# A change to a kernel

A Trainium2 kernel in raw Bass. Each change is traced through the code before it is run; then its result is given, and at the end why.

## The inputs

From the reference program:

~~~python
D_MODEL = 1024
BATCH = 1
SEQ = 512
DEPTH = 2
CHUNK = 64
N_META = 16
N_HEADS = 8
N_KV_HEADS = 2
HEAD_DIM = 128
KV_GROUP = N_HEADS // N_KV_HEADS
ATTN_WIDTH = N_HEADS * HEAD_DIM
IDX_HEADS = 8
IDX_DIM = 64
TOPK_MAX = 256
Q_BLOCK = 64
ROPE_THETA = 10000.0
RNN_WIDTH = D_MODEL
RNN_BLOCKS = 8
RNN_BLOCK_DIM = RNN_WIDTH // RNN_BLOCKS
RNN_CONV = 4
LRU_C = 8.0
CONV_WIDTH = D_MODEL
CONV_KERNEL = 31
D_FF = -(-8 * D_MODEL // (3 * 256)) * 256
N_BRANCH = 3
NORM_EPS = 1e-6
IN_SPLITS = (
    N_HEADS * HEAD_DIM,
    N_KV_HEADS * HEAD_DIM,
    N_KV_HEADS * HEAD_DIM,
    IDX_HEADS * IDX_DIM,
    IDX_DIM,
    IDX_HEADS,
    RNN_WIDTH,
    RNN_WIDTH,
    2 * CONV_WIDTH,
    N_BRANCH * D_MODEL,
)
IN_WIDTH = sum(IN_SPLITS)
DEPTH_2 = 1
GRID_W = 64
HEAD_DIM_2 = 64
ATTN_W = N_HEADS * HEAD_DIM_2
NA_WIN_H = 8
NA_WIN_W = 16
SSM_W = 512
SSM_GROUP = 16
SSM_GROUPS = SSM_W // SSM_GROUP
SSM_STATE = 64
N_DIR = 2
DT_MIN = 1e-3
DT_MAX = 1e-1
LAMBDA_RE_MAX = -1e-4
def setup_inputs(seed=0):
    out = dict(first_inputs(seed))
    for name, value in second_inputs(seed + 1).items():
        if name != "x":
            out[name + "_2"] = value
    return out
def setup_inputs(seed=0):
    import zlib
    import numpy as np
    out = dict(_drawn_inputs(seed))
    spreads = {}
    factors = {'mix_norm_g': 4.162,
     'q_norm_g': 8.0,
     'k_norm_g': 8.0,
     'rnn_ba': 8.0,
     'rnn_bx': 8.0,
     'conv_dw_b': 4.627,
     'conv_ln_g': 7.586,
     'conv_ln_b': 8.0,
     'ffn_norm_g': 4.947,
     'ffn1_norm_2': 4.015,
     'mix_norm_2': 6.203,
     'na_rpb_2': 64.0,
     'ssm_lam_re_2': 64.0,
     'ssm_lam_im_2': 38.976,
     'ssm_log_dt_2': 41.424,
     'ssm_b_re_2': 55.72,
     'ssm_b_im_2': 55.424,
     'ssm_c_re_2': 55.44,
     'ssm_c_im_2': 55.184,
     'ssm_glu_b_2': 200.0,
     'ffn2_norm_2': 15.692,
     'ple_norm_2': 200.0,
     'ple_w_gate_2': 29.28,
     'p_2': 7.408,
     'ple_w_proj_2': 7.397}
    for name, (base, spread) in spreads.items():
        noise = np.random.default_rng([zlib.crc32(name.encode()), seed]).standard_normal(out[name].shape)
        drawn = base * np.exp(spread * noise) if base else spread * noise
        out[name] = __import__('jax').numpy.asarray(drawn.astype(out[name].dtype))
    for name, factor in factors.items():
        out[name] = (out[name] * factor).astype(out[name].dtype)
    return out
~~~

## The kernel

This version passes the check below. Parts that the changes do not touch are left out, as marked.

~~~python
from contextlib import ExitStack
import numpy as np
import concourse.bass as bass
from concourse import mybir
F32 = mybir.dt.float32
F32R = mybir.dt.float32r
ALU = mybir.AluOpType
ACT = mybir.ActivationFunctionType
AX = mybir.AxisListType
P = 128
D = 1024
KD = D // P
DEPTH = 2
META = 16
SEQ = 512
# ... lines 16 to 19 left out
KV = 2
HD = 128
IXH = 8
# ... lines 23 to 25 left out
CONV = 4
DW = 31
NQT = SEQ // P
# ... lines 29 to 43 left out
NC = SEQ // SC
# ... lines 45 to 47 left out
QT = [NQT + 1, NQT]
# ... lines 49 to 65 left out
        self.b0, self.used, self.tiles, self.per, self.only = block, tuple(used), tiles, per, only
# ... lines 67 to 81 left out
PHASES += [("up2", 2 * KF, 1), ("down2", 8, 3), ("sin2", 4, 1), ("qkv2", 12, 1), ("glu2", 4, 1), ("mg_ssm2", 16, 1, 0),
           ("att2", 4, 0, 1), *ATT_MERGE, ("out2", 8, 1), ("up3", 2 * KF, 1), ("down3", 8, 3), *PLE]
def plan():
    at, block, used = {}, 0, [0, 0, 0]
# ... lines 86 to 98 left out
LAYER_COLS = [("mix_g", 8), ("q_g", 1), ("k_g", 1), ("cw", CONV * 8), ("cb", 8), ("ba", 8), ("bx", 8), ("lam", 8),
# ... lines 100 to 102 left out
    at, n = {}, 0
# ... lines 104 to 108 left out
        at[name] = n
        n += w
    return at, n
def build(nc, A_w, A_par, A_h, A_rope, A_gate, A_natab, A_namask, A_ssm, A_chunk, A_p, A_ident, A_out):
    AT, NBLK = plan()
    SRC = places(AT, NBLK)
    COL, NPAR = columns()
    ROW = T1 * 4
    with ExitStack() as ctx:
        sems = {}
        def sem(name):
            if name not in sems:
                sems[name] = ctx.enter_context(nc.semaphore(name))
            return sems[name]
# ... lines 123 to 147 left out
        def at(name, shape, off, dt=F32):
            n = 4
            for s in shape[1:]:
                n *= s
            assert ARENA + off + n <= END, (name, ARENA + off + n - END)
            return nc.alloc_sbuf_tensor_at(name, shape, dt, offset=ARENA + off), off + (n + 31) // 32 * 32
        o = 0
        q, o = at("q", [P, HEADS, T1], o)
        k, o = at("k", [P, KV, T1], o)
        v, o = at("v", [P, 5, KV * HD], o)
        mask, o = at("mask", [P, NQT, T1], o)
        wi, o = at("wi", [P, NQT, IXH], o)
        merged, end_merged = at("merged", [P, KD, T1], o)
        vT, o1 = at("vT", [P, KV, T1], o)
        rnn_w, o1 = at("rnn_w", [P, 2, 8, P], o1)
        assert o1 <= end_merged
        bhi, o = at("bhi", [P, KD, T1], end_merged, F32R)
        blo, o = at("blo", [P, KD, T1], o, F32R)
        area1 = o
        qi, o = at("qi", [P, 4, T1], o)
        ki, o = at("ki", [P, T1], o)
        rope, area2 = at("rope", [P, 4, T1], o)
        cu, _ = at("cu", [P, KD, T1], area1)
        ghi, _ = at("ghi", [P, KD, T1], area1, F32R)
        cgate, _ = at("cgate", [P, KD, T1], 0)
        glo, _ = at("glo", [P, KD, T1], 0, F32R)
        o = area2
        rx, o = at("rx", [P, T1 + CONV - 1], o)
        ru, o = at("ru", [P, T1], o)
        rr, o = at("rr", [P, T1], o)
        ri, o = at("ri", [P, T1], o)
        rt, o = at("rt", [P, T1], o)
        ra, o = at("ra", [P, T1], o)
        rb, o = at("rb", [P, T1], o)
        rh, o = at("rh", [P, T1], o)
        rg, o = at("rg", [P, T1], o)
        o = area2
        tsq, o = at("tsq", [P, 2, T1], o)
        tqg, o = at("tqg", [P, 2, T1], o)
        tsw, o = at("tsw", [P, 2, T1], o)
# ... lines 188 to 194 stand in the diff
        csq, _ = at("csq", [P, 2, T1], o)
        pts, o = at("pts", [P, 5, P], o)
        cx, o = at("cx", [P, 2, T1 + DW - 1], o)
        sg, o = at("sg", [P, T1], o)
        mt, o = at("mt", [P, T1], o)
        mx, o = at("mx", [P, 4], o)
        nmx, o = at("nmx", [P, 4], o)
        rsum, o = at("rsum", [P, 4], o)
        rrs, o = at("rrs", [P, 4], o)
        cstat, _ = at("cstat", [P, 3, T1], area2)
        o = area2
        fsq, o = at("fsq", [P, 2, T1], o)
        facc, o = at("facc", [P, T1], o)
        ftmp, o = at("ftmp", [P, 2, T1], o)
        fstd, o = at("fstd", [P, T1], o)
        frs, o = at("frs", [P, T1], o)
        o = 0
        ahi, o = at("ahi", [P, KF, T1], o, F32R)
        alo, o = at("alo", [P, KF, T1], o, F32R)
        fsl_place = o
        fsl, o = at("fsl", [P, T1], o)
        fpr, o = at("fpr", [P, T1], o)
        S = SEQ
        o = 0
        attn_hi, o = at("attn_hi", [P, 4, S], o, F32R)
        attn_lo, o = at("attn_lo", [P, 4, S], o, F32R)
        place_of_z = o
        zhi, o = at("zhi", [P, 4, S], o, F32R)
        zlo, o = at("zlo", [P, 4, S], o, F32R)
        place_of_u = o
        uin, o = at("uin", [P, 4, S], o)
        yv, o = at("yv", [P, 4, S], o)
        place_of_q = o
        q2, o = at("q2", [P, 4, S], o)
        k2, o = at("k2", [P, 4, S], o)
        v2, base2 = at("v2", [P, 4, S], o)
        w1s, o = at("w1s", [P, 8, 2, P], 0)
        ap_, o = at("ap_", [P, 2, 8, 4, 32], o)
        assert o <= place_of_z
        st_, o = at("st_", [P, 2, 8, NC + 1], place_of_z)
        w8, o = at("w8", [P, 8, NC], o)
        bb, o = at("bb", [P, 2, 8, 32], o)
        assert o <= place_of_u
        o = base2
        smp, o = at("smp", [P, 3, 32], o)
        sbc, o = at("sbc", [P, 4, 8, 32], o)
        spw, o = at("spw", [P, 20, 32], o)
        lc_r, o = at("lc_r", [P, 32, 5], o)
        lc_i, o = at("lc_i", [P, 32, 5], o)
        lb_r, o = at("lb_r", [P, 32, 4], o)
        lb_i, o = at("lb_i", [P, 32, 4], o)
        chk, o = at("chk", [P, NC], o)
        place_of_reps = o
        reps, o = at("reps", [P, 2, 8, 4, 32], o)
        zz, _ = at("zz", [P, 2, 8, NC], place_of_reps)
        cp_, o = at("cp_", [P, 2, 8, 5, 32], o)
        tm_, o = at("tm_", [P, 4, P], o)
        us, o = at("us", [P, 2, 4, NC], o)
        cs_, o = at("cs_", [P, 2, 8, NC], o)
        m4, o = at("m4", [P, 8, NC], o)
        merged2, o = at("merged2", [P, KD, S], base2)
        natab, o = at("natab", [P, HEADS, NAR, GW], o)
        namask, o = at("namask", [P, GW], o)
        sm2, o = at("sm2", [P, 3, S], place_of_u)
# ... lines 259 to 265 stand in the diff
        mlo, _ = at("mlo", [P, KD, S], place_of_u, F32R)
        o = 0
        psg, o = at("psg", [P, 2, S], o)
        pmt, o = at("pmt", [P, S], o)
        pin, o = at("pin", [P, 2, S], fsl_place)
        plo, o = at("plo", [P, 2, S], fsl_place, F32R)
        phi, o = at("phi", [P, 2, S], o, F32R)
        assert o <= area2
        o = 6 * ROW
        yout, o = at("yout", [P, KD, S], o)
        acc = [ctx.enter_context(nc.psum_tensor(f"acc{i}", [P, 2, 512], F32)) for i in range(2)]
        aux = [ctx.enter_context(nc.psum_tensor(f"aux{i}", [P, 2, 512], F32)) for i in range(2)]
        evac = [sem("acc0_evacuated"), sem("acc1_evacuated")]
        pe_block = sem("pe_block_done")
        def halves(ap2, T):
            return ap2.rearrange("p (a b) -> p a b", a=2)
        def accv(s, T):
            return halves(acc[s][:, 0, :], T) if T == 512 else acc[s][:, :, 0:T // 2]
        def col(name, layer=None, j=0, n=1):
            c = COL[(name, layer)] if layer is not None else COL[name]
            return par[:, c + j:c + j + n]
        def h_ready(eng, phase):
            n = phase.tiles
            for i in (n - 2, n - 1):
                eng.wait_ge(evac[phase.slot(i)], phase.nth(i) + 1)
        def hview(T):
            return h[:, :, T1 - T:T1]
        NORMS = ["mix0", "ffn0", "mix1", "ffn1", "ffn2_1", "mix2", "ffn2_2", "ple2", "final"]
        NORM_G = [("mix_g", 0), ("ffn_g", 0), ("mix_g", 1), ("ffn_g", 1), ("ffn1_g", None), ("mix2_g", None),
                  ("ffn2_g", None), ("ple_g", None), ("final_g", None)]
        NORM_AFTER = [None, "out0", "down0", "out1", "down1", "down2", "out2", "down3", "ple2"]
        NORM_T = [T1] * 3 + [SEQ] * 6
        block = ctx.enter_context(nc.Block())
        @block.sync
        def _(sp):
            for b in range(NBLK):
# ... lines 302 to 309 left out
        def _(pool):
            pool.wait_ge(sem("consts_set"), 3)
            def split(b, r, n):
# ... lines 313 to 319 left out
                pool.tensor_tensor(lo, w, hi.bitcast(F32), ALU.subtract).then_inc(sem("w_split"), 1)
# ... lines 321 to 325 left out
        def _(pe):
# ... lines 327 to 341 left out
            def tile(ph, i, rhs, T, nk=KD, m=0, step=0, each=None):
                s = ph.slot(i)
                n = ph.nth(i) + m * (step // 2)
                if ph.nth(i):
                    pe.wait_ge(evac[s], n)
                for c in range(ph.per):
                    b = ph.block(i) + c
                    pe.wait_ge(sem("w_split"), b + 1 + m * (step * ph.per))
                    k0, kk = cuts(nk, ph.per)[c]
                    if each is None:
                        products(s, b % 2, k0, kk, rhs, T, c == 0, c == ph.per - 1).then_inc(pe_block, 1)
                        continue
                    ready, base = each
                    for j in range(kk):
                        pe.wait_ge(sem(ready), base + k0 + j + 1)
                        p = products(s, b % 2, k0 + j, 1, rhs, T, c == 0 and j == 0, c == ph.per - 1 and j == kk - 1, w0=j)
                    p.then_inc(pe_block, 1)
# ... lines 359 to 369 left out
            def R(hi, lo, T, o=0):
                return lambda j: (hi[:, j, o:o + T], lo[:, j, o:o + T])
# ... lines 372 to 378 left out
            def ffn(i, up, down, T):
                sumsq(i)
                for j in range(2):
                    tile(AT[up], j, R(nhi, nlo, T), T, each=("norm_lo", i * KD) if j == 0 else None)
                with pe.Fori(1, KF) as m:
                    for j in range(2):
                        tile(AT[up], j, R(nhi, nlo, T), T, m=m, step=2)
                for j in range(2):
                    tile(AT[down], j, R(ahi, alo, T), T, nk=KF, each=("ff_lo", FFI[up] * KF + 1) if j == 0 else None)
                with pe.Fori(1, KD // 2) as m:
                    for j in range(2):
                        tile(AT[down], j, R(ahi, alo, T), T, nk=KF, m=m, step=2)
            def proj(l):
                qk, rhs = AT[f"qk{l}"], R(nhi, nlo, T1)
                T, mine = LT[l], R(nhi, nlo, LT[l], LO[l])
# ... lines 394 to 401 left out
                for e in range(10):
                    tile(qk, e, mine if e < 8 else rhs, T if e < 8 else T1,
                         each=("norm_lo", 2 * l * KD) if e == 0 else None)
# ... lines 405 to 422 left out
                for i in range(NQT):
# ... lines 424 to 426 left out
            def index(l):
                pe.wait_ge(sem("qi_done"), 5 * (l + 1))
                pe.wait_ge(sem("wi_copied"), l + 1)
                for i in range(NQT):
                    W = META + P * (i + 1)
                    for hh in range(IXH):
                        it = (l * NQT + i) * IXH + hh
                        if it >= 2:
                            pe.wait_ge(sem("ix_relu"), it - 1)
# ... lines 436 to 441 left out
            def rnn(l):
                ph, rhs = AT[f"rnn{l}"], R(nhi, nlo, T1)
                T, mine = LT[l], R(nhi, nlo, LT[l], LO[l])
                def gates(n):
                    it = l * 8 + n
                    pe.wait_ge(sem("rnn_conv"), 4 * (it + 1))
                    if n == 0:
                        pe.wait_ge(sem("rnn_w_loaded"), 16 * (l + 1))
                        pe.wait_ge(sem("ix_relu"), (l + 1) * NQT * IXH)
# ... lines 451 to 463 left out
            def ln_mean(l):
                for n in range(KD):
# ... lines 466 to 468 left out
                    W = LT[l] // 2
# ... lines 470 to 473 left out
            def ln_square(l):
                for n in range(KD):
                    pe.wait_ge(sem("cv_square"), l * 8 + n + 1)
                    W = LT[l] // 2
# ... lines 478 to 481 left out
            def mix(l):
# ... lines 483 to 486 left out
                def shape(i):
                    return (P, META + i * P, META + (i + 1) * P) if i < NQT else (META, 0, META)
# ... lines 489 to 500 left out
                def turn(j):
                    hh, i = items[j]
                    r, _, W = shape(i)
# ... lines 504 to 510 left out
                def values(j):
                    hh, i = items[j]
                    r, _, W = shape(i)
# ... lines 514 to 518 left out
                    for c, w in ps:
                        out = acc[s][:, 0, i * P:(i + 1) * P] if i < NQT else acc[s][:, 1, 0:META]
# ... lines 521 to 523 left out
                def merge_part(j):
# ... lines 525 to 530 left out
                    rhs = R(bhi, blo, T, o) if i else R(nhi, nlo, T, o)
# ... lines 532 to 555 left out
            def neighbours():
                items = [(hh, i) for hh in range(HEADS) for i in range(NQT)]
# ... lines 558 to 573 left out
                def merge_part(j):
                    i, a, z, end = NA_PARTS[j % NQT]
                    t = 2 * (j // NQT) + i
# ... lines 577 to 582 left out
                    rhs = R(zhi, zlo, S) if i else R(nhi, nlo, S)
# ... lines 584 to 604 left out
            def ssm():
                qkv = lambda i: tile(AT["qkv2"], i, R(nhi, nlo, S), S)
# ... lines 607 to 650 left out
            for l in range(DEPTH):
# ... lines 652 to 654 left out
                for n in range(16):
                    tile(AT[f"conv{l}"], n, R(nhi, nlo, T1), T1)
                rnn(l)
                mix(l)
                T, mine, branch = LT[l], R(nhi, nlo, LT[l], LO[l]), R(bhi, blo, LT[l], LO[l])
                ph = AT[f"mg_att{l}"]
                tile(ph, 0, mine, T)
                tile(ph, 1, branch, T, each=("br_lo", (l * 3 + 1) * KD))
                with pe.Fori(1, KD) as m:
                    tile(ph, 0, mine, T, m=m, step=2)
                    tile(ph, 1, branch, T, m=m, step=2)
                for n in range(KD):
                    if n == GATES_TO_MEAN:
                        ln_mean(l)
                    if n == GATES_TO_SQUARE:
                        ln_square(l)
                    tile(AT[f"conv_gate{l}"], n, mine, T)
                for n in range(KD):
                    tile(AT[f"conv_out{l}"], n, branch, T, each=("br_lo", (l * 3 + 2) * KD) if n == 0 else None)
                merges = R(ghi, glo, T, LO[l])
                for j in range(2):
                    tile(AT[f"out{l}"], j, merges, T, each=("mg_lo", l * KD) if j == 0 else None)
                with pe.Fori(1, KD // 2) as m:
                    for j in range(2):
                        tile(AT[f"out{l}"], j, merges, T, m=m, step=2)
                ffn(2 * l + 1, f"up{l}", f"down{l}", LT[l])
            ffn(4, "up2", "down2", SEQ)
            sumsq(5)
            for i in range(4):
                tile(AT["sin2"], i, R(nhi, nlo, S), S, each=("norm_lo", 5 * KD) if i == 0 else None)
            ssm()
            turn_v2()
            pe.wait_ge(sem("y_lo"), 4)
            for i in range(4):
                tile(AT["glu2"], i, R(zhi, zlo, S), S, nk=4)
            neighbours()
            for i in range(4):
                tile(AT[f"att_gate{2 * i}"], 0, R(nhi, nlo, S), S)
                b = AT[f"att_products{i}"].b0
                pe.wait_ge(sem("w_split"), b + 1)
                if i == 0:
                    pe.wait_ge(evac[1], AT["att2"].nth(3) + 1)
                    pe.wait_ge(sem("na_pt"), HEADS * NQT)
                if i >= 2:
                    pe.wait_ge(sem("att_product"), 2 * (i - 1))
                for e in range(2):
# ... lines 701 to 708 stand in the diff
            sumsq(7)
            pe.wait_ge(sem("p_lo"), 2)
            for half in range(2):
                b = AT[f"ple_products{half}"].b0
                pe.wait_ge(sem("w_split"), b + 1)
                if half:
                    pe.wait_ge(sem("ple_product"), 4)
                for e in (2, 3, 0, 1):
                    if (half, e) == (0, 0):
                        pe.wait_ge(sem("norm_std"), 8)
                    m = short(e, b % 2, 2 * e, 2, R(phi, plo, S))
                m.then_inc(pe_block, 1)
                for i in range(5) if half == 0 else range(5, KD):
                    tile(AT[f"ple_gate{i}"], 0, R(nhi, nlo, S), S, each=("norm_lo", 7 * KD) if i == 0 else None)
            sumsq(8)
        @block.scalar
        def _(act):
            def block_done(b):
                act.wait_ge(pe_block, b)
            def norm(i):
                T = NORM_T[i]
                if i == 0:
                    act.wait_ge(sem("h_loaded"), 16)
                    for j in range(KD):
                        if j >= 2:
                            act.wait_ge(sem("norm_added"), j - 1)
                        act.activation(fsq[:, j % 2, :], h[:, j, :], ACT.Square).then_inc(sem("norm_square"), 1)
                act.wait_ge(sem("norm_summed"), i + 1)
                act.activation(halves(fstd[:, 0:T], T), aux[0][:, :, 0:T // 2], ACT.Sqrt, bias=EPS, scale=1.0 / D)\
                   .then_inc(sem("norm_std"), 1)
                if i == 8:
                    return
                for j in range(KD):
                    act.wait_ge(sem("norm_scaled"), i * KD + j + 1)
                    act.activation(nhi[:, j, 0:T], ftmp[:, j % 2, 0:T], ACT.Copy).then_inc(sem("norm_hi"), 1)
            def ffn(i, up, T):
# ... lines 745 to 747 left out
                with act.Fori(0, KF) as m:
# ... lines 749 to 759 left out
            def squares(i, ph):
                with act.Fori(0, KD // 2) as m:
# ... lines 762 to 766 left out
            def proj(l):
# ... lines 768 to 797 left out
                for e in range(5):
# ... lines 799 to 808 left out
                    else:
                        act.activation(halves(x[0:64], T1), a[0:64], ACT.Copy)
                        act.activation(halves(x[64:128], T1), a[0:64], ACT.Copy)
                        act.activation(halves(wbuf[:, :], T1), a[64:96], ACT.Copy, scale=IXH ** -0.5 * IXD ** -0.5)\
# ... lines 813 to 828 left out
                act.activation(wi[:, :, :], aux[0][:, 1, 0:NQT * 32].rearrange("p (a b) -> p a b", a=NQT)[:, :, 0:IXH],
                               ACT.Copy).then_inc(sem("wi_copied"), 1)
            def index(l):
                for i in range(NQT):
                    W = META + P * (i + 1)
                    for hh in range(IXH):
                        it = (l * NQT + i) * IXH + hh
# ... lines 836 to 839 left out
                        act.activation(tsq[:, hh % 2, 0:W], src, ACT.Relu).then_inc(sem("ix_relu"), 1)
            def rnn(l):
# ... lines 842 to 866 left out
                act.wait_ge(sem("rnn_pad"), l + 1)
                for n in range(8):
# ... lines 869 to 873 left out
                    act.activation(halves(rx[:, CONV - 1:], T1), accv(sx, T1), ACT.Copy).then_inc(evac[sx], 1)
# ... lines 875 to 894 left out
            def mg_att(l):
                ph, T, o = AT[f"mg_att{l}"], LT[l], LO[l]
                with act.Fori(0, KD) as m:
# ... lines 898 to 947 left out
            def mix(l):
# ... lines 949 to 951 left out
                def heads_out(hh):
                    s = ph.slot(hh)
                    m = act.activation(q[:, hh, META:], acc[s][:, 0, :], ACT.Copy)
                    if QT[l] > NQT:
                        m = act.activation(q[:, hh, 0:META], acc[s][:, 1, 0:META], ACT.Copy)
                    m.then_inc(evac[s], 1)
                def exps(j):
                    b = j % 3
                    r, W = (P, META + (items[j][1] + 1) * P) if items[j][1] < NQT else (META, META)
# ... lines 961 to 963 left out
                def turned(j):
# ... lines 965 to 968 left out
                    if i < NQT:
# ... lines 970 to 975 left out
                def share(j):
                    b = j % 3
                    r, W = (P, META + (items[j][1] + 1) * P) if items[j][1] < NQT else (META, META)
# ... lines 979 to 1001 left out
            def neighbours():
                items = [(hh, i) for hh in range(HEADS) for i in range(NQT)]
# ... lines 1004 to 1117 left out
                        block_done(ph.block(3) + 1)
                    act.activation(zhi[:, i], yv[:, i], ACT.Copy).then_inc(sem("z_hi"), 1)
            def square_of(n):
                act.wait_ge(sem("ple_added"), n + 1)
                act.wait_ge(sem("norm_added"), n + 8 * KD)
                act.activation(fsq[:, 0], h[:, n], ACT.Square).then_inc(sem("norm_square"), 1)
            act.dma_start(h[:, :, :], A_h).then_inc(sem("h_loaded"), 16)
            act.dma_start(par[:, :], A_par).then_inc(sem("par_loaded"), 16)
            act.dma_start(ident[:, :], A_ident).then_inc(sem("ident_loaded"), 16)
            for l in range(DEPTH):
                norm(2 * l)
                act.wait_ge(sem("norm_lo"), (2 * l + 1) * KD)
                act.dma_start(rope[:, :, :], A_rope.rearrange("a p n -> p a n")).then_inc(sem("rope_loaded"), 16)
                act.dma_start(rnn_w[:, :, :, :].rearrange("p a b c -> p a (b c)"), A_gate[l].rearrange("a p n -> p a n"))\
                   .then_inc(sem("rnn_w_loaded"), 16)
                proj(l)
                index(l)
                if l == 0:
                    act.wait_ge(sem("lam_abs"), 1)
                    act.activation(prep[:, 1, :], prep[:, 0, :], ACT.Exp, scale=-1.0).then_inc(sem("lam_exp"), 1)
                conv_gates(l)
                act.wait_ge(sem("spc_done"), 1)
                rnn(l)
                mix(l)
                att_split(l)
                mg_att(l)
                squares(2 * l + 1, AT[f"out{l}"])
                ffn(2 * l + 1, f"up{l}", LT[l])
            ffn(4, "up2", SEQ)
            norm(5)
            act.wait_ge(sem("norm_lo"), 6 * KD)
            ssm_parameters()
            ph = AT["sin2"]
            for i in range(4):
                block_done(ph.block(i) + 1)
                act.activation(halves(uin[:, i], S), accv(ph.slot(i), S), ACT.Copy).then_inc(evac[ph.slot(i)], 1)
# ... lines 1154 to 1168 stand in the diff
            for n in range(KD):
                block_done(AT[f"ple_gate{n}"].b0 + 1)
                if n >= 2:
                    act.wait_ge(sem("ple_product"), n - 1)
                act.activation(halves(psg[:, n % 2], S), accv(n % 2, S), ACT.Sigmoid).then_inc(evac[n % 2], 1)
                if n:
                    square_of(n - 1)
            square_of(KD - 1)
            norm(8)
        @block.vector
        def _(dve):
            def block_done(b):
                dve.wait_ge(pe_block, b)
            chain = [0]
            def then(ins):
                chain[0] += 1
                ins.then_inc(sem("dve_step"), 1)
                dve.wait_ge(sem("dve_step"), chain[0])
            def norm(i):
                T = NORM_T[i]
                name, l = NORM_G[i]
                if i == 0:
                    then(dve.memset(facc[:, :], 0.0))
                    for j in range(KD):
                        dve.wait_ge(sem("norm_square"), j + 1)
                        if j:
                            dve.wait_ge(sem("norm_added"), j)
                        dve.tensor_tensor(facc[:, :], facc[:, :], fsq[:, j % 2], ALU.add).then_inc(sem("norm_added"), 1)
                    dve.wait_ge(sem("par_loaded"), 16)
                dve.wait_ge(sem("norm_std"), i + 1)
                then(dve.reciprocal(frs[:, 0:T], fstd[:, 0:T]))
                for j in range(KD):
                    if i < 8:
                        if j >= 2:
                            dve.wait_ge(sem("norm_lo"), i * KD + j - 1)
                        dve.scalar_tensor_tensor(ftmp[:, j % 2, 0:T], hview(T)[:, j], col(name, l, j), frs[:, 0:T],
                                                 ALU.mult, ALU.mult).then_inc(sem("norm_scaled"), 1)
                        dve.wait_ge(sem("norm_hi"), i * KD + j + 1)
                        dve.tensor_tensor(nlo[:, j, 0:T], ftmp[:, j % 2, 0:T], nhi[:, j, 0:T].bitcast(F32), ALU.subtract)\
# ... lines 1208 to 1211 left out
            def ffn(i, up, down, T, scale):
                norm(i)
                ph, f = AT[up], FFI[up]
                with dve.Fori(0, KF) as m:
# ... lines 1216 to 1221 left out
                    dve.tensor_tensor(alo[:, bass.ds(m, 1), 0:T], fpr[:, 0:T].unsqueeze(1),
                                      ahi[:, bass.ds(m, 1), 0:T].bitcast(F32), ALU.subtract).then_inc(sem("ff_lo"), 1)
                if up == "up3":
                    dve.wait_ge(sem("p_hi"), 1)
                    for n in range(2):
                        dve.tensor_tensor(plo[:, n], pin[:, n], phi[:, n].bitcast(F32), ALU.subtract).then_inc(sem("p_lo"), 1)
                add_to_h(AT[down], T, i + 1, scale)
            def add_to_h(ph, T, i, scale=1.0):
                dve.wait_ge(sem("norm_summed"), i)
                dve.memset(facc[:, :], 0.0).then_inc(sem("norm_clear"), 1)
                with dve.Fori(0, KD // 2) as m:
# ... lines 1233 to 1255 left out
                    then(dve.reciprocal(trs[:, 0:T], tstd[:, 0:T]))
                    dst = q[:, e, o:] if e < 8 else k[:, e - 8]
                    dve.tensor_tensor(dst, x, trs[:, 0:T], ALU.mult).then_inc(sem("qk_done"), 1)
                for e in range(5):
                    T, o = (LT[l], LO[l]) if e < 4 else (T1, 0)
                    x, w = tqg[:, e % 2, 0:T], tsw[:, e % 2, 0:T]
                    dve.wait_ge(sem("qi_swap"), l * 5 + e + 1)
                    then(dve.tensor_tensor(x, x, rope[:, 2, o:], ALU.mult))
                    then(dve.tensor_tensor(w, w, rope[:, 3, o:], ALU.mult))
                    dst = qi[:, e, o:] if e < 4 else ki[:, :]
                    dve.tensor_tensor(dst, x, w, ALU.add).then_inc(sem("qi_done"), 1)
            def index(l):
                dve.wait_ge(sem("wi_copied"), l + 1)
                for i in range(NQT):
                    W = META + P * (i + 1)
                    sc = mask[:, i, 0:W]
                    for hh in range(IXH):
                        it = (l * NQT + i) * IXH + hh
                        r, w = tsq[:, hh % 2, 0:W], wi[:, i, hh:hh + 1]
                        dve.wait_ge(sem("ix_relu"), it + 1)
                        if hh == 0:
                            dve.tensor_scalar(sc, r, w, None, ALU.mult).then_inc(sem("ix_acc"), 1)
                        else:
                            dve.wait_ge(sem("ix_acc"), it)
                            dve.scalar_tensor_tensor(sc, r, w, sc, ALU.mult, ALU.add).then_inc(sem("ix_acc"), 1)
                dve.wait_ge(sem("ix_acc"), (l + 1) * NQT * IXH)
            def choose(l, n):
                for i in range(NQT):
                    W = META + P * (i + 1)
                    sc = mask[:, i, 0:W]
                    if n == 0:
                        then(dve.memset(mask[0:CHUNK, i, W - CHUNK:W], BARRED))
                    for _ in range(TOPK // 8 // KD):
                        then(dve.max(top8[:, :], sc))
                        then(dve.match_replace(sc, top8[:, :], sc, CHOSEN))
                    if n == KD - 1:
# ... lines 1292 to 1300 stand in the diff
                    dve.wait_ge(evac[ph.slot(2 * n)], ph.nth(2 * n) + 1)
                    if n:
                        dve.wait_ge(sem("rnn_iu"), it)
                        dve.wait_ge(sem("rnn_gates"), it)
                    for j in range(CONV):
                        t = CONV - 1 - j
                        w = col("cw", l, t * 8 + n)
                        if j == 0:
                            dve.tensor_scalar(ru[:, :], rx[:, t:t + T1], w, col("cb", l, n), ALU.mult, ALU.add)\
                               .then_inc(sem("rnn_conv"), 1)
                        else:
                            dve.wait_ge(sem("rnn_conv"), 4 * it + j)
                            dve.scalar_tensor_tensor(ru[:, :], rx[:, t:t + T1], w, ru[:, :], ALU.mult, ALU.add)\
                               .then_inc(sem("rnn_conv"), 1)
                def rest(n):
                    it = l * 8 + n
                    dve.wait_ge(sem("rnn_i"), it + 1)
                    dve.scalar_tensor_tensor(ri[:, :], ri[:, :], 1.0, ru[:, :], ALU.add, ALU.mult).then_inc(sem("rnn_iu"), 1)
                    if n < 7:
                        taps(n + 1)
                    dve.wait_ge(sem("rnn_t"), it + 1)
                    dve.wait_ge(sem("rnn_a2"), it + 1)
                    dve.scalar_tensor_tensor(rb[:, :], rb[:, :], 1.0, rt[:, :], ALU.add, ALU.mult).then_inc(sem("rnn_m"), 1)
                    dve.wait_ge(sem("rnn_sqrt"), it + 1)
                    dve.wait_ge(sem("rnn_iu"), it + 1)
                    dve.tensor_tensor(rb[:, :], rb[:, :], ri[:, :], ALU.mult).then_inc(sem("rnn_b"), 1)
                    dve.wait_ge(sem("rnn_b"), it + 1)
                    dve.wait_ge(sem("rnn_a"), it + 1)
                    dve.tensor_tensor_scan(rh[:, :], ra[:, :], rb[:, :], 0.0, ALU.mult, ALU.add).then_inc(sem("rnn_scan"), 1)
                    dve.wait_ge(sem("rnn_scan"), it + 1)
                    dve.wait_ge(evac[ph.slot(2 * n + 1)], ph.nth(2 * n + 1) + 1)
                    T, o = LT[l], LO[l]
                    dve.tensor_tensor(rh[:, o:], rh[:, o:], rg[:, 0:T], ALU.mult).then_inc(sem("rnn_out"), 1)
                    dve.wait_ge(sem("br_hi"), (l * 3) * KD + n + 1)
                    dve.tensor_tensor(blo[:, n, o:], rh[:, o:], bhi[:, n, o:].bitcast(F32), ALU.subtract).then_inc(sem("br_lo"), 1)
                taps(0)
                for n in range(8):
# ... lines 1338 to 1343 stand in the diff
                    dve.tensor_tensor(halves(cu[:, n], T1), accv(1, T1), halves(csg[:, :], T1), ALU.mult)\
                       .then_inc(evac[1], 1)
                    choose(l, n)
                dve.sem_inc(sem("mask_done"), 1)
            def conv_taps(l):
                then(dve.memset(cx[:, :, 0:DW - 1], 0.0))
                for n in range(0, KD, 2):
                    done = (l * 8 + n) * DW
                    if n:
                        dve.wait_ge(sem("cv_conv"), done)
                    then(dve.tensor_copy(cx[:, :, DW - 1:], cu[:, n:n + 2]))
                    for j in range(DW):
                        t = DW - 1 - j
                        for z in range(2):
                            w = col("dw", l, t * 8 + n + z)
                            x, y = cx[:, z, t + LO[l]:t + T1], cu[:, n + z, LO[l]:]
                            if j == 0:
                                dve.tensor_scalar(y, x, w, col("db", l, n + z), ALU.mult, ALU.add).then_inc(sem("cv_conv"), 1)
                            else:
                                dve.wait_ge(sem("cv_conv"), done + 2 * j - 1 + z)
                                dve.scalar_tensor_tensor(y, x, w, y, ALU.mult, ALU.add).then_inc(sem("cv_conv"), 1)
                            yield
            def merged_tile(l, ph, i, m, gate, inst):
                T, o = LT[l], LO[l]
                s = ph.slot(i)
                block_done(ph.block(i) + 1)
                dve.wait_ge(sem("mg_add"), (2 * l + inst - 1) * KD + m + 1)
                dve.tensor_tensor(halves(mt[:, 0:T], T), accv(s, T), halves(gate, T), ALU.mult).then_inc(evac[s], 1)
                dve.wait_ge(evac[s], ph.nth(i) + 1)
                dve.tensor_tensor(merged[:, m, o:], merged[:, m, o:], mt[:, 0:T], ALU.add).then_inc(sem("mg_add"), 1)
            def mg_att(l, taps):
                ph, T, o = AT[f"mg_att{l}"], LT[l], LO[l]
                for n in range(KD):
                    dve.wait_ge(sem("br_hi"), (l * 3 + 1) * KD + n + 1)
                    dve.tensor_tensor(blo[:, n, o:], q[:, n, o:], bhi[:, n, o:].bitcast(F32), ALU.subtract).then_inc(sem("br_lo"), 1)
                for m in range(KD):
                    dve.wait_ge(evac[ph.slot(0)], ph.nth(2 * m) + 1)
                    merged_tile(l, ph, 2 * m + 1, m, sg[:, 0:T], 1)
                    for _ in range(TAPS_MERGE):
                        next(taps, None)
                for _ in taps:
                    pass
                dve.wait_ge(sem("cv_mean_read"), l + 1)
                for n in range(KD):
                    dve.tensor_tensor(cu[:, n, o:], cu[:, n, o:], cstat[:, 0, 0:T], ALU.subtract).then_inc(sem("cv_centred"), 1)
# ... lines 1389 to 1392 left out
                for n in range(KD):
                    dve.wait_ge(sem("br_hi"), (l * 3 + 2) * KD + n + 1)
                    dve.tensor_tensor(blo[:, n, o:], cu[:, n, o:], bhi[:, n, o:].bitcast(F32), ALU.subtract).then_inc(sem("br_lo"), 1)
                cg, co = AT[f"conv_gate{l}"], AT[f"conv_out{l}"]
                def low(n):
                    dve.wait_ge(sem("mg_hi"), l * KD + n + 1)
                    dve.tensor_tensor(glo[:, n, o:], merged[:, n, o:], ghi[:, n, o:].bitcast(F32), ALU.subtract)\
# ... lines 1400 to 1406 left out
            def mix(l, taps):
# ... lines 1408 to 1410 left out
                def score(j):
                    hh, i = items[j]
                    r, W = (P, META + (i + 1) * P) if i < NQT else (META, META)
# ... lines 1414 to 1418 left out
                    add = mask[0:r, i, 0:W] if i < NQT else zeros[0:r, 0:W]
# ... lines 1420 to 1423 left out
                def share(j):
                    hh, i = items[j]
                    r, W = (P, META + (i + 1) * P) if i < NQT else (META, META)
# ... lines 1427 to 1434 left out
                for j in range(len(items)):
                    share(j)
                    for _ in range(TAPS_ITEM[l][0]):
# ... lines 1438 to 1440 left out
                    for _ in range(TAPS_ITEM[l][1]):
# ... lines 1442 to 1448 left out
            def neighbours():
                items = [(hh, i) for hh in range(HEADS) for i in range(NQT)]
# ... lines 1451 to 1465 left out
                def part(t):
                    dve.wait_ge(sem("attn2_hi"), t + 1)
                    dve.tensor_tensor(attn_lo[:, t], acc[1][:, 0, :], attn_hi[:, t].bitcast(F32), ALU.subtract)\
# ... lines 1469 to 1473 left out
                for j in range(len(items)):
# ... lines 1475 to 1485 left out
                    if i == NQT - 1:
                        block_done(mg.block(2 * hh + 1) + 1)
                        then(dve.tensor_scalar(sg2[:, :], sg2[:, :], 0.5, 0.5, ALU.mult, ALU.add))
                        dve.tensor_tensor(halves(merged2[:, hh], S), accv(0, S), halves(sg2[:, :], S), ALU.mult)\
# ... lines 1490 to 1492 left out
            def reduce_angle(out, kk, x):
                then(dve.tensor_scalar(kk, x, float(1.0 / TWO_PI), MAGIC, ALU.mult, ALU.add))
                then(dve.tensor_scalar(kk, kk, MAGIC, None, ALU.subtract))
# ... lines 1496 to 1499 left out
            def ssm():
# ... lines 1501 to 1528 left out
                tt(w(14), w(14), w(15), ALU.subtract)
# ... lines 1530 to 1533 left out
                for p in range(5):
# ... lines 1535 to 1543 left out
                    if p < 4:
# ... lines 1545 to 1547 left out
                        tt(w(16), w(16), w(18), ALU.subtract)
# ... lines 1549 to 1552 left out
                for r in range(4):
# ... lines 1554 to 1562 left out
                    tt(bb[:, 0], bb[:, 0], t3, ALU.subtract)
# ... lines 1564 to 1607 left out
                    tt(zi, zi, t, ALU.subtract)
# ... lines 1609 to 1614 left out
                    for z, (a, b2, op) in enumerate(((zr, zi, ALU.subtract), (zi, zr, ALU.add))):
# ... lines 1616 to 1624 left out
                for r in range(4):
                    dve.wait_ge(sem("y_hi"), r + 1)
                    dve.tensor_tensor(zlo[:, r], yv[:, r], zhi[:, r].bitcast(F32), ALU.subtract).then_inc(sem("y_lo"), 1)
# ... lines 1628 to 1632 left out
                for i in range(4):
                    dve.wait_ge(sem("z_hi"), i + 1)
                    dve.tensor_tensor(zlo[:, i], yv[:, i], zhi[:, i].bitcast(F32), ALU.subtract).then_inc(sem("z_lo"), 1)
# ... lines 1636 to 1643 left out
                then(dve.reciprocal(pp(4), pp(4)))
                then(dve.tensor_tensor(pp(4), pp(4), pp(1), ALU.mult))
                then(dve.tensor_tensor(pp(5), pp(4), pp(4), ALU.mult))
                then(dve.tensor_scalar(pp(6), pp(5), 1.0 / 17, 1.0 / 15, ALU.mult, ALU.add))
                for d in (13, 11, 9, 7, 5, 3, 1):
                    then(dve.tensor_tensor(pp(6), pp(6), pp(5), ALU.mult))
                    then(dve.tensor_scalar(pp(6), pp(6), 1.0 / d, None, ALU.add))
                then(dve.tensor_tensor(pp(6), pp(6), pp(4), ALU.mult))
                then(dve.tensor_scalar(pp(3), pp(3), 0.0, None, ALU.max))
                then(dve.scalar_tensor_tensor(pp(6), pp(6), 2.0, pp(3), ALU.mult, ALU.add))
                for l in range(DEPTH):
                    for g, name in enumerate(("ba", "bx")):
                        then(dve.tensor_scalar(hba[:, l, g], col(name, l, 0, 8), 0.5, None, ALU.mult))
                then(dve.tensor_scalar(spc[:, :, :].rearrange("p a b -> p (a b)"), pp(6), 4.0, None, ALU.mult))
                dve.tensor_scalar(nspc[:, :, :].rearrange("p a b -> p (a b)"), pp(6), -4.0, None, ALU.mult)\
                   .then_inc(sem("spc_done"), 1)
            then(dve.memset(ones[:, :], 1.0))
            dve.sem_inc(sem("consts_set"), 1)
            then(dve.memset(zeros[:, :], 0.0))
            for name in ("mg_add", "ff_lo"):
                dve.sem_inc(sem(name), 1)
            dve.sem_inc(sem("consts_set"), 2)
            for l in range(DEPTH):
                norm(2 * l)
                proj(l)
                index(l)
                if l == 0:
                    decay_rates()
                conv_inputs(l)
                rnn(l)
                taps = conv_taps(l)
                mix(l, taps)
                mg_att(l, taps)
                add_to_h(AT[f"out{l}"], LT[l], 2 * l + 1)
                ffn(2 * l + 1, f"up{l}", f"down{l}", LT[l], 1.0)
            ffn(4, "up2", "down2", SEQ, 0.5)
# ... lines 1680 to 1698 stand in the diff
            dve.wait_ge(sem("norm_summed"), 8)
            dve.memset(facc[:, :], 0.0).then_inc(sem("norm_clear"), 1)
            dve.wait_ge(sem("norm_clear"), 8)
            for n in range(KD):
                dve.wait_ge(evac[n % 2], AT[f"ple_gate{n}"].nth(0) + 1)
                block_done(AT[f"ple_products{n // 4}"].b0 + 1)
                if n:
                    dve.wait_ge(sem("ple_added"), n)
                dve.tensor_tensor(pmt[:, :], aux[n % 4 // 2][:, n % 2, :], psg[:, n % 2], ALU.mult)\
                   .then_inc(sem("ple_product"), 1)
                dve.wait_ge(sem("ple_product"), n + 1)
                hv = h[:, n, T1 - S:T1]
                dve.tensor_tensor(hv, hv, pmt[:, :], ALU.add).then_inc(sem("ple_added"), 1)
                dve.wait_ge(sem("norm_square"), n + (8 * KD + 1))
                dve.wait_ge(sem("norm_added"), n + 8 * KD)
                dve.tensor_tensor(facc[:, :], facc[:, :], fsq[:, 0], ALU.add).then_inc(sem("norm_added"), 1)
            norm(8)
def cmul(dve, then, out_r, out_i, a, b, t, minus, last, twice=False):
    each = lambda o, x, y, op: then(dve.tensor_tensor(o, x, y, op))
    each(out_r, a[0], b[0], ALU.mult)
    each(t, a[1], b[1], ALU.mult)
    then(dve.tensor_tensor(out_r, out_r, t, ALU.subtract))
    each(out_i, a[0], b[1], ALU.mult)
    each(t, a[1], b[0], ALU.mult)
    then(dve.tensor_tensor(out_i, out_i, t, ALU.add))
    if minus:
        then(dve.tensor_scalar(out_i, out_i, -1.0, None, ALU.mult))
    dve.sem_inc(last, 4 if twice else 2)
def blocks_of(w):
    K, M = w.shape
    nk, per = K // P, -(-K // (P * BLK))
    t = w.reshape(nk, P, M // P, P).transpose(2, 1, 0, 3)
    out = np.zeros((M // P, P, per * BLK, P), w.dtype)
    for c, (k0, kk) in enumerate(cuts(nk, per)):
        out[:, :, c * BLK:c * BLK + kk] = t[:, :, k0:k0 + kk]
# ... lines 1734 to 1751 left out
def kernel(**inputs):
    import concourse.bacc as _bacc
    from concourse.bass_utils import run_bass_kernel_spmd as _run
    I = {n: np.asarray(a) for n, a in inputs.items()}
# ... lines 1756 to 1775 left out
    for l in range(DEPTH):
        cols += [tiles(I["mix_norm_g"][l], 8), tiles(I["q_norm_g"][l], 1), tiles(I["k_norm_g"][l], 1),
                 *[tiles(I["rnn_conv_w"][l, t], 8) for t in range(CONV)], tiles(I["rnn_conv_b"][l], 8),
# ... lines 1779 to 1822 left out
~~~

## The check

Each version is built for the chip and then run in the instruction-level simulator with its race detector on. The run must end, and the outputs must be finite and agree with the reference within bounds. A version can fail by a data race, a semaphore race, a deadlock, NaN or inf, wrong values, a read of memory that it has not written, or a refusal by the build. The simulator fills memory that was never written with NaN and refuses most reads of bytes that still belong to an earlier tile.

## Change 1, to the kernel above

~~~diff
--- before.py
+++ after.py
@@ -188,7 +188,7 @@
         tstd, o = at("tstd", [P, T1], o)
         trs, o = at("trs", [P, T1], o)
         wbuf, o = at("wbuf", [32, T1], o)
-        top8, o = at("top8", [P, 8], o)
+        top8, _ = at("top8", [P, 8], area2 + 9 * ROW + 64)
         csg, _ = at("csg", [P, T1], area2 + 6 * ROW)
         o = area2
         sm, o = at("sm", [P, 3, T1], o)
@@ -259,7 +259,8 @@
         pts2, o = at("pts2", [P, 4, P], o)
         sg2, o = at("sg2", [P, S], o)
         mt2, o = at("mt2", [P, S], o)
-        sga, _ = at("sga", [P, 2, S], place_of_u)
+        sga, o1 = at("sga", [P, 2, S], base2 + 4 * KD * S)
+        mta, _ = at("mta", [P, S], o1)
         sc2, o = at("sc2", [P, 4, 3], o)
         assert o <= place_of_q
         mhi, _ = at("mhi", [P, KD, S], place_of_q, F32R)
@@ -701,8 +702,9 @@
                     m = short((2 * i + e) % 4, b % 2, 4 * e, 4, R(attn_hi, attn_lo, S))
                 m.then_inc(pe_block, 1)
                 tile(AT[f"att_gate{2 * i + 1}"], 0, R(nhi, nlo, S), S)
-            pe.wait_ge(sem("m2_lo"), KD)
-            with pe.Fori(0, KD // 2) as m:
+            for j in range(2):
+                tile(AT["out2"], j, R(mhi, mlo, S), S, each=("m2_lo", 0) if j == 0 else None)
+            with pe.Fori(1, KD // 2) as m:
                 for j in range(2):
                     tile(AT["out2"], j, R(mhi, mlo, S), S, m=m, step=2)
             ffn(6, "up3", "down3", SEQ)
@@ -1154,15 +1156,18 @@
             h_ready(act, ph)
             ssm()
             neighbours()
+            def merged_high(n):
+                act.wait_ge(sem("m2_add"), n + 1)
+                act.activation(mhi[:, n], merged2[:, n], ACT.Copy).then_inc(sem("m2_hi"), 1)
             for n in range(KD):
                 ph = AT[f"att_gate{n}"]
                 block_done(ph.b0 + 1)
                 if n >= 2:
                     act.wait_ge(sem("att_product"), n - 1)
                 act.activation(halves(sga[:, n % 2], S), accv(n % 2, S), ACT.Sigmoid).then_inc(evac[n % 2], 1)
-            for n in range(KD):
-                act.wait_ge(sem("m2_add"), n + 1)
-                act.activation(mhi[:, n], merged2[:, n], ACT.Copy).then_inc(sem("m2_hi"), 1)
+                if n:
+                    merged_high(n - 1)
+            merged_high(KD - 1)
             squares(6, AT["out2"])
             ffn(6, "up3", SEQ)
             norm(7)
@@ -1292,9 +1297,6 @@
                         then(dve.tensor_scalar(sc, sc, CHOSEN, NEG, ALU.not_equal, ALU.mult))
                         then(dve.memset(mask[0:CHUNK, i, W - CHUNK:W], NEG))
             def rnn(l):
-                dve.wait_ge(sem("ix_relu"), (l + 1) * NQT * IXH)
-                dve.memset(rx[:, 0:CONV - 1], 0.0).then_inc(sem("rnn_pad"), 1)
-                dve.wait_ge(sem("rnn_pad"), l + 1)
                 ph = AT[f"rnn{l}"]
                 def taps(n):
                     it = l * 8 + n
@@ -1338,6 +1340,9 @@
                     rest(n)
             def conv_inputs(l):
                 ph = AT[f"conv{l}"]
+                dve.wait_ge(sem("ix_relu"), (l + 1) * NQT * IXH)
+                dve.memset(rx[:, 0:CONV - 1], 0.0).then_inc(sem("rnn_pad"), 1)
+                dve.wait_ge(sem("rnn_pad"), l + 1)
                 for n in range(KD):
                     block_done(ph.block(2 * n + 1) + 1)
                     dve.wait_ge(evac[0], ph.nth(2 * n) + 1)
@@ -1680,19 +1685,20 @@
             norm(5)
             ssm()
             neighbours()
+            def merged_low(n):
+                dve.wait_ge(sem("m2_hi"), n + 1)
+                dve.tensor_tensor(mlo[:, n], merged2[:, n], mhi[:, n].bitcast(F32), ALU.subtract).then_inc(sem("m2_lo"), 1)
             for n in range(KD):
                 dve.wait_ge(evac[n % 2], AT[f"att_gate{n}"].nth(0) + 1)
                 block_done(AT[f"att_products{n // 2}"].b0 + 1)
-                dve.tensor_tensor(mt2[:, :], aux[n % 4 // 2][:, n % 2, :], sga[:, n % 2], ALU.mult)\
+                dve.tensor_tensor(mta[:, :], aux[n % 4 // 2][:, n % 2, :], sga[:, n % 2], ALU.mult)\
                    .then_inc(sem("att_product"), 1)
                 dve.wait_ge(sem("att_product"), n + 1)
-                dve.tensor_tensor(merged2[:, n], merged2[:, n], mt2[:, :], ALU.add).then_inc(sem("m2_add"), 1)
-                if n + 1 < KD:
-                    dve.wait_ge(sem("m2_add"), n + 1)
-            dve.wait_ge(sem("m2_add"), KD)
-            for n in range(KD):
-                dve.wait_ge(sem("m2_hi"), n + 1)
-                dve.tensor_tensor(mlo[:, n], merged2[:, n], mhi[:, n].bitcast(F32), ALU.subtract).then_inc(sem("m2_lo"), 1)
+                dve.tensor_tensor(merged2[:, n], merged2[:, n], mta[:, :], ALU.add).then_inc(sem("m2_add"), 1)
+                dve.wait_ge(sem("m2_add"), n + 1)
+                if n:
+                    merged_low(n - 1)
+            merged_low(KD - 1)
             add_to_h(AT["out2"], SEQ, 6)
             ffn(6, "up3", "down3", SEQ, 0.5)
             norm(7)
~~~

### Trace

1. The hunks, in order.
 - H1: `top8` moves from area2+19008 to `area2 + 9 * ROW + 64`.
 - H2: `sga` moves from `place_of_u` to `base2 + 4 * KD * S`; a new `mta` [P, S] follows it.
 - H3, tensor engine: the first two `out2` tiles leave the loop; tile 0 waits on `m2_lo` per k-tile. The loop starts at 1.
 - H4, scalar engine: `merged_high(n-1)` moves into the sigmoid loop (`m2_add`, `m2_hi`).
 - H5 and H6, vector engine: the clearing of `rx[:, 0:3]` and `rnn_pad` move from `rnn` to the head of `conv_inputs`.
 - H7, vector engine: the product goes to `mta`, and `merged_low(n-1)` moves into the loop (`m2_hi`, `m2_lo`).

2. Layout of the first arena. T1 is 528, so ROW is 2112. q ends at 16896, k at 21120, v at 26240, mask at 34688, wi at 34816, merged at 51712, bhi at 68608, blo at 85504 (area1), qi at 93952, ki at 96064, and rope at 104512 (area2). Relative to area2: rx is 0..2124 (padded to 2144), ru starts at 2144, rr 4256, ri 6368, rt 8480, ra 10592, rb 12704, rh 14816, rg 16928..19040. csg is 12672..14784. The old top8 at 19008..19040 lay under the end of rg. The new one is 19072..19104, clear of rg.

3. Does the new top8 meet another live tile? The mix set from area2 (sm 6336, pts 2560, cx 4480, sg and mt, four small tiles) ends at 17728; the norm set ends at 14784. Nothing live in layer 0 or 1 lies at 19072. `dve.max(top8...)` writes before `match_replace` reads it, through `then`. The growth is 64 bytes over rg's end; END is in lines left out, so that total cannot be formed.

4. H5/H6: what does the early `rnn_pad` release? The scalar engine passes `act.wait_ge(sem("rnn_pad"), l + 1)` and may write rx, and the gate output rg, while the vector engine is still in `conv_inputs`. The vector engine touches csg, cu, mask and top8 there. rx 12..2124 meets none of them, and rg 16928..19040 meets none now that top8 has moved.

5. Can ra or rb, which overlap csg, be written early? The gate products on the tensor engine wait `rnn_conv` at 4*(it+1). Those increments come from `taps`, which follows all of `conv_inputs` in the vector queue. Whether lines 875 to 894 use another scratch before that is left out; the printed dependencies (`rnn_i`, `rnn_t`, `rnn_a2`) run through the gates.

6. Is the cleared pad itself safe? It overlaps `tsq[:, 0]`. `index` ends with `dve.wait_ge(sem("ix_acc"), (l + 1) * NQT * IXH)`, so the vector reads are done, and the moved wait on `ix_relu` (32, then 64) covers the scalar writes. `rnn_pad` becomes 1 and 2, as the waits ask. Layer 0's `taps` read the pad long before layer 1's clear. In between, norm tiles overwrite it, and layer 1 clears it again after its own index. The three removed lines reappear whole, before `taps(0)`.

7. Do evacuation counts mix? In `conv_inputs`, `evac[1]` is raised by the vector engine, and for rnn tile 1 by the scalar engine. The tensor engine starts rnn tile 1 only after `pe.wait_ge(evac[s], n)` has seen the vector's conv increment, and the scalar engine needs that tile. The increments are therefore ordered. `evac[0]` may already be past the value awaited by the vector engine; it never falls, and the awaited increment came earlier from the same scalar queue.

8. Layout of the second arena, S = 512. attn_hi and attn_lo 0..16384, zhi and zlo ..32768, place_of_u 32768, place_of_q 49152, q2 ..57344, k2 ..65536, v2 ..73728 (base2). merged2 is 73728..90112. `base2 + 4 * KD * S` is 73728 + 16384 = 90112, exactly its end. sga is 90112..94208, mta 94208..96256. mhi is 49152..65536 and mlo 32768..49152. The old sga and mt2 lay under mlo, so early mlo writes would have hit them; the new places do not.

9. sga and mta lie on the start of natab. Is natab finished? sga is first written after the scalar engine's own `neighbours()`, whose exponentials need the vector engine's table-added scores, and after `block_done(ph.b0 + 1)` for att_gate0, which the tensor engine issues after its `neighbours()`. Matmuls complete in program order by the Trainium skill's TensorE page, so every attention product is finished. The score lines are left out, but the chain score, exponential, transpose, product covers natab. mta is a later vector write, also behind the sigmoid's `evac`. Next users: `alo` (46464..92928), fsl (92928) and fpr. They serve up3, after out2 and its norm, hence after the last vector read of sga and mta. pin at 92928 aliases fsl, which up3 uses, so its load has to follow up3's loop; that line is left out.

10. mlo covers uin, yv, sm2, pts2, sg2, mt2 and sc2. Their tensor reads end before att_gate0 completes. Scalar reads precede the `m2_hi` increment on a strict FIFO queue, and vector reads precede the `m2_add` increment that the vector engine itself waits for before each `merged_low`. The att products read attn_hi and attn_lo below 16384, and gates read nhi and nlo; neither overlaps.

11. Do H4 and H7 wait on each other? n = 0: sigmoid 0, product 0, add 0 (`m2_add` 1). n = 1: after att_products0 the tensor engine does gate 1; the scalar engine does sigmoid 1, then `merged_high(0)` needs `m2_add` 1, met. The vector engine does product 1, add 1, then `merged_low(0)` needs `m2_hi` 1, met. n = 4: gate 4 needs `evac[0]` from sigmoid 2; att_products2 needs `att_product` 2, met by n = 1. The scalar engine needs `att_product` 3 for sigmoid 4, met by n = 2; that product needs only sigmoid 2 and att_products1. Before `merged_low(3)` the vector engine has raised `m2_add` to 5; `merged_high(3)` needs 4. n = 7: sigmoid 7, `merged_high(6)` on 7, then `merged_high(7)` on 8; `merged_low(7)` on `m2_hi` 8. No cycle. sga[n % 2] is rewritten after product n-2 by the kept wait; mta is rewritten only after the vector engine waits `m2_add` n+1.

12. H3: tile 0 waits `m2_lo` 0+0+j+1, so 1 to 8 for j = 0..7. Each value also implies mhi[j], since `merged_low` waits `m2_hi` before it. Tile 1 follows with all eight seen. Accumulation flags start at j == 0 and stop at j == kk - 1. The loop from 1 to 3 asks `w_split` b+1+2m and `evac` nth+m: six tiles, eight in all. acc slots 0 and 1 are guarded by the evacuations of gates 6 and 7. Tile 0 may start while the last products are read from aux, which is a different tensor.

13. Legality: mta and sga are fp32 SBUF operands of a vector multiply with a single PSUM input. `mhi` and `mlo` keep their F32R writers. `o1` does not disturb `o`, so sc2 and its assertion stay.

14. No fault was found. The riskiest new access is the scalar write of rx and rg during `choose`, closed by top8's new offset; the gate products' wait on `rnn_conv` closes that of ra and rb over csg. Next is sga on natab, closed by `block_done(ph.b0 + 1)` after `neighbours()`. The residual risk is in unprinted lines: END, and scratch used by the scalar `rnn`. The forecast is a pass.

Verdict before the run: it passes the check (chance of passing: 86 in 100).

### Result

The version passed the check. It also gave the right result on a Trainium2 chip.

## Why change 1 passed

A near version failed with a data race:

~~~text
RaceCondition: Single-core race (core 0)
WRITE(rg_88) without proper synchronization with prior op READ(top8_95) which is DVE instruction #304, but this WRITE is only synchronized with DVE instructions through #282.
Prior Instruction I-21032 : DVE MatchReplace wait:S[dve_step]>=221 out=[dt.float32@mask_66_set+1584:[[2112, 128], [1, 528]]] in=[dt.float32@top8_95_set:[[8, 128], [1, 8]], dt.float32@mask_66_set+1584:[[2112, 128], [1, 528]]] imm_value=-3.4e+38  update:S[dve_step]++1
[cut]
~~~

From that version to this one:

~~~diff
--- before.py
+++ after.py
@@ -189,5 +189,5 @@
         trs, o = at("trs", [P, T1], o)
         wbuf, o = at("wbuf", [32, T1], o)
-        top8, _ = at("top8", [P, 8], area2 + 9 * ROW)
+        top8, _ = at("top8", [P, 8], area2 + 9 * ROW + 64)
         csg, _ = at("csg", [P, T1], area2 + 6 * ROW)
         o = area2
~~~

The change moves the `rnn_pad` increment to the head of `conv_inputs`. From then on the scalar engine may pass `act.wait_ge(sem("rnn_pad"), l + 1)` and fill `rx` and `rg` while the vector engine is still in `choose`, running `max` and `match_replace` through `top8`. No printed wait orders those `rg` writes after the `top8` reads, so only the addresses can keep them apart.

Relative to `area2`, `rg` occupies 16928 to 19040. With `area2 + 9 * ROW`, `top8` occupies 19008 to 19040, the last 32 bytes of `rg`. With `+ 64` it occupies 19072 to 19104.

The near version differs in that line alone. Its message names WRITE(`rg_88`) against READ(`top8_95`), vector instruction #304, with the write synchronized only through #282. The read is I-21032, a MatchReplace on `mask_66_set+1584`, which is 3 × 528, the fourth query tile.

The kernel before the change also had `top8` at 19008. There the pad was cleared in `rnn`, after `conv_inputs` and all of `choose`, so `rnn_pad` held the write back.

The rule, from the message and the code: accesses by two engines to shared SBUF bytes, at least one of them a write, need an order between them, such as a semaphore wait, or separate addresses. The chip run also gave the right result.

The trace in hindsight. The forecast was right. Steps 2 and 4 decided it: `rg` ends at 19040, the new `top8` starts at 19072, and the early `rnn_pad` lets `rg` be written during `choose`. The near version's message confirms that pair. 

Step 3 left END unprinted; the build settles that the space suffices. Step 5 rested on left-out scalar lines for `ra` and `rb` over `csg`, and step 9 on the left-out score lines and the unseen load of `pin`; the pass shows that the checker found no race there. The early `mhi` and `mlo` writes and the new `sga` and `mta` places of steps 8 to 11 raised none either.

To carry over. When a semaphore increment that releases another engine is moved earlier, list every buffer that engine may then write and compare byte ranges with every scratch buffer still in use, since an overlap harmless under the old order becomes a race.
